# A change to a kernel

A Trainium2 kernel in Tile for eight cores. Each change is traced through the code before it is run; then its result is given, and at the end why.

## The inputs

From the reference program:

~~~python
D_MODEL = 1024
BATCH = 1
SEQ = 256
DEPTH = 2
CHUNK = 64
Q_BLOCK = 128
HEAD_DIM = 64
A_HEADS = 8
A_KV_HEADS = 2
A_WINDOW = 128
A_WINDOW_CHUNKS = A_WINDOW // CHUNK
B_HEADS = 8
FORGET_BIAS_INIT = 2.0
C_HEADS = D_MODEL // (2 * HEAD_DIM)
A_Q = A_HEADS * HEAD_DIM
A_KV = A_KV_HEADS * HEAD_DIM
B_W = B_HEADS * HEAD_DIM
EVEN_IN = A_Q + 2 * A_KV + 3 * B_W + B_HEADS
EVEN_MIX = A_Q + B_W
C_QK = 2 * C_HEADS * HEAD_DIM
C_V = C_HEADS * 2 * HEAD_DIM
ODD_IN = 2 * C_QK + C_V
D_FF = 2816
N_EXPERTS = 8
TOP_K = 2
D_FF_EXPERT = 3584
MOE_BLOCK = 256
N_EVEN = (DEPTH + 1) // 2
N_ODD = DEPTH // 2
ALPHA = (2.0 * DEPTH) ** 0.25
BETA = (8.0 * DEPTH) ** -0.25
LN_EPS = 1e-5
RMS_EPS = 1e-5
NEG_INF = -1e30
kernel_name = "hybrid_swa_fox_diffattn_moe_deepnorm"
_drawn_inputs = setup_float32
def setup_float32(seed: int = 0) -> dict:
    key = jax.random.key(0)
    ks = iter(jax.random.split(key, 32))
    def nrm(shape, scale):
        return scale * jax.random.normal(next(ks), shape, jnp.float32)
    D = D_MODEL
    return {
        "x": nrm((BATCH, SEQ, D), 1.0),
        "e_w_in": nrm((N_EVEN, D, EVEN_IN), D ** -0.5),
        "e_b_forget": FORGET_BIAS_INIT + nrm((N_EVEN, B_HEADS), 0.1),
        "e_sinks": nrm((N_EVEN, A_HEADS), 0.5),
        "e_w_out": nrm((N_EVEN, EVEN_MIX, D), BETA * EVEN_MIX ** -0.5),
        "e_ln1_g": 1.0 + nrm((N_EVEN, D), 0.02),
        "e_ln1_b": nrm((N_EVEN, D), 0.02),
        "e_w_gate": nrm((N_EVEN, D, D_FF), D ** -0.5),
        "e_w_up": nrm((N_EVEN, D, D_FF), D ** -0.5),
        "e_w_down": nrm((N_EVEN, D_FF, D), BETA * D_FF ** -0.5),
        "e_ln2_g": 1.0 + nrm((N_EVEN, D), 0.02),
        "e_ln2_b": nrm((N_EVEN, D), 0.02),
        "o_w_in": nrm((N_ODD, D, ODD_IN), D ** -0.5),
        "o_lambda_q1": nrm((N_ODD, HEAD_DIM), 0.1),
        "o_lambda_k1": nrm((N_ODD, HEAD_DIM), 0.1),
        "o_lambda_q2": nrm((N_ODD, HEAD_DIM), 0.1),
        "o_lambda_k2": nrm((N_ODD, HEAD_DIM), 0.1),
        "o_subln_g": 1.0 + nrm((N_ODD, 2 * HEAD_DIM), 0.02),
        "o_w_out": nrm((N_ODD, C_V, D), BETA * C_V ** -0.5),
        "o_ln1_g": 1.0 + nrm((N_ODD, D), 0.02),
        "o_ln1_b": nrm((N_ODD, D), 0.02),
        "o_w_router": nrm((N_ODD, D, N_EXPERTS), D ** -0.5),
        "o_w_gate": nrm((N_ODD, N_EXPERTS, D, D_FF_EXPERT), D ** -0.5),
        "o_w_up": nrm((N_ODD, N_EXPERTS, D, D_FF_EXPERT), D ** -0.5),
        "o_w_down": nrm((N_ODD, N_EXPERTS, D_FF_EXPERT, D), BETA * D_FF_EXPERT ** -0.5),
        "o_ln2_g": 1.0 + nrm((N_ODD, D), 0.02),
        "o_ln2_b": nrm((N_ODD, D), 0.02),
    }
def setup_float32(seed=0):
    import zlib
    import numpy as np
    out = dict(_drawn_inputs(seed))
    spreads = {}
    factors = {'e_b_forget': 64.0,
     'e_sinks': 8.0,
     'o_lambda_q1': 3.264,
     'o_lambda_k1': 5.007,
     'o_lambda_q2': 3.233,
     'o_lambda_k2': 4.407,
     'o_subln_g': 7.521,
     'o_ln2_g': 7.793,
     'o_ln2_b': 7.844}
    for name, (base, spread) in spreads.items():
        noise = np.random.default_rng([zlib.crc32(name.encode()), seed]).standard_normal(out[name].shape)
        drawn = base * np.exp(spread * noise) if base else spread * noise
        out[name] = __import__('jax').numpy.asarray(drawn.astype(out[name].dtype))
    for name, factor in factors.items():
        out[name] = (out[name] * factor).astype(out[name].dtype)
    return out
def setup_inputs():
    return {k: jnp.asarray(v).astype(jnp.bfloat16) for k, v in setup_float32(0).items()}
~~~

## The kernel

This version passes the check below. Parts that the changes do not touch are left out, as marked.

~~~python
import math
import ml_dtypes
import numpy as np
import concourse.bass as bass
from concourse import mybir
F32 = mybir.dt.float32
BF = mybir.dt.bfloat16
ACT = mybir.ActivationFunctionType
ALU = mybir.AluOpType
AX = mybir.AxisListType
RG = [list(range(8))]
# ... lines 12 to 17 stand in the diff
    return {
        "e_w_gate": (None, None, c),
        "e_w_up": (None, None, c),
        "e_w_down": (None, c, None),
        "o_w_gate": (None, None, None, c),
        "o_w_up": (None, None, None, c),
        "o_w_down": (None, None, c, None),
    }
def _tables():
    i = np.arange(128)[:, None]
    t = {}
    q = np.concatenate([np.zeros(128), np.ones(256)]).astype(int)
    k = np.concatenate([np.arange(128), np.arange(256)])
    qq = q[None, :] * 128 + i
    kk = k[None, :]
    dist = np.abs(qq - kk).astype(np.float32)
    cq, ck = qq // 64, kk // 64
    t["da"] = np.where((ck == cq) | (ck == cq - 1), -dist, NEG)
    t["dc"] = np.where(ck <= cq, -dist, NEG)
    t["mb"] = np.where(kk <= qq, 0.0, NEG)
    t["u0"] = (i <= kk).astype(np.float32)
    u1 = ((i + 128) <= kk).astype(np.float32)
    t["u1"] = u1[:, 256:384]
    t["id"] = np.eye(128, dtype=np.float32)
    sel = np.zeros((128, 2, 32), np.float32)
    for p in range(128):
# ... lines 44 to 89 stand in the diff
        wkk = st([128, 8, 128], BF, "wk")
# ... lines 91 to 158 stand in the diff
                cc.wait_inc(cc.sems[0], inc, acquire=[dst])
        def mm(o, l, r, start, stop, **kw):
            return nc.tensor.matmul(o, lhsT=l, rhs=r, start=start, stop=stop, **kw)
        def softmax_rows(S, extra=None):
            m = wk.tile([128, 2], F32, name="m")
            nc.vector.reduce_max(out=m[:, 0:1], in_=S[:, 0:128], axis=AX.X)
            nc.vector.reduce_max(out=m[:, 1:2], in_=S[:, 128:384], axis=AX.X)
            nb = wk.tile([128, 2], F32, name="nb")
            if extra is not None:
                nc.vector.tensor_scalar(out=nb[:], in0=m[:], scalar1=extra, scalar2=-0.125, op0=ALU.max, op1=ALU.mult)
            else:
                nc.vector.tensor_scalar(out=nb[:], in0=m[:], scalar1=-0.125, scalar2=None, op0=ALU.mult)
            l = wk.tile([128, 2], F32, name="l")
            P = wk.tile([128, 384], BF, name="P")
            nc.scalar.activation(P[:, 0:128], S[:, 0:128], ACT.Exp, bias=nb[:, 0:1], scale=0.125, accum_out=l[:, 0:1])
            nc.scalar.activation(P[:, 128:384], S[:, 128:384], ACT.Exp, bias=nb[:, 1:2], scale=0.125, accum_out=l[:, 1:2])
            return P, l, nb
        def transpose3(Pn):
            T = ps(BF)
            nc.tensor.transpose(T[:, 0:128], Pn[:, 0:128], ident)
            nc.tensor.transpose(T[:, 128:256], Pn[:, 128:256], ident)
            nc.tensor.transpose(T[:, 256:384], Pn[:, 256:384], ident)
# ... lines 181 to 191 stand in the diff
            mv = st([128, 2], F32, name + "m")
            nc.vector.tensor_copy(mv[:], pst[:, 0:2])
            m2 = st([128, 1], F32, name + "m2")
            nc.vector.scalar_tensor_tensor(out=m2[:], in0=mv[:, 0:1], scalar=mv[:, 0:1], in1=mv[:, 1:2], op0=ALU.mult, op1=ALU.subtract)
            nc.vector.tensor_scalar(out=m2[:], in0=m2[:], scalar1=-1.0, scalar2=EPS, op0=ALU.mult, op1=ALU.add)
            lnv = st([128, 1], F32, name + "lv")
# ... lines 198 to 211 stand in the diff
            T = ps(BF)
            nc.tensor.transpose(T[:, 0:128], y16[:, 0:128], ident)
            nc.tensor.transpose(T[:, 128:256], y16[:, 128:256], ident)
# ... lines 215 to 221 stand in the diff
            return g[:, :, k, :].rearrange("p r (b t) -> p b r t", b=2)
        def outproj(ot, w, name):
            og = st([128, 8, 32], BF, name + "og")
            exchange(og[:], ot[:], rearrange="R p (S x) -> S p R x")
            z = ps()
            for r in range(8):
                for q in range(4):
                    mm(z[q * 32:q * 32 + 32, 0:256], og[:, r, :], w[:, r, q * 256:(q + 1) * 256], r == 0, r == 7,
# ... lines 230 to 236 stand in the diff
                for q in range(4):
# ... lines 238 to 244 stand in the diff
        skf = st([128, 1], F32, "skf")
# ... lines 246 to 252 stand in the diff
                nc.tensor.transpose(T[:, k * 128:(k + 1) * 128], xs[:, b, k * 128:(k + 1) * 128], ident)
            Tv = T[:].rearrange("p (k t) -> p k t", k=8)
            nc.vector.tensor_copy(xT[:, 0:4, b * 128:(b + 1) * 128], Tv[:, 0:4])
# ... lines 256 to 262 stand in the diff
            for k in range(8):
                mm(pq[:, 0:256], wq_[:, k, :], mov(k), k == 0, k == 7)
            nc.vector.tensor_copy(qz_[0:64, 0], pq[0:64, 0:256])
            nc.scalar.copy(qz_[64:128, 1], pq[64:128, 0:256])
            pk = ps()
            for k in range(8):
                mm(pk[:, 0:256], wk_[:, k, :], mov(k), k == 0, k == 7)
            kk = st([128, 256], BF, name + "kk")
            nc.vector.tensor_copy(kk[:], pk[:, 0:256])
            v = st([128, 2, 128], BF, name + "v")
            pvs = []
            if stat is None:
                pv = ps()
                for k in range(8):
                    mm(pv[:, 0:256], wv_[:, k, :], mov(k), k == 0, k == 7)
                vt = st([128, 256], BF, name + "vt")
                nc.scalar.copy(vt[:], pv[:, 0:256])
                TV = ps(BF)
                for b in range(2):
                    nc.tensor.transpose(TV[:, b * 128:(b + 1) * 128], vt[:, b * 128:(b + 1) * 128], ident)
# ... lines 283 to 317 left out
        for c0, c1, kn in ((0, 128, 128), (128, 384, 256)):
# ... lines 319 to 325 left out
            mm(SB[:, c0:c1], lbc(llo, 0), tab("u0", c0, c1), False, True)
        ot = st([128, 256], BF, "ot")
        otv = ot[:].rearrange("p (s b t) -> p b s t", s=8, b=2)
        for hd, S in ((0, SA), (1, SB)):
            P, l, nb = softmax_rows(S, sk8[:, 0:1] if hd == 0 else None)
            if hd == 0:
                es = wk.tile([128, 2], F32, name="es")
                nc.scalar.activation(es[:], nb[:], ACT.Exp, bias=skf[:, 0:1])
                nc.vector.tensor_add(l[:], l[:], es[:])
            r = wk.tile([128, 2], F32, name="r")
            nc.vector.reciprocal(r[:], l[:])
            Pn = wk.tile([128, 384], BF, name="Pn")
            nc.vector.tensor_scalar(out=Pn[:, 0:128], in0=P[:, 0:128], scalar1=r[:, 0:1], scalar2=None, op0=ALU.mult)
            nc.vector.tensor_scalar(out=Pn[:, 128:384], in0=P[:, 128:384], scalar1=r[:, 1:2], scalar2=None, op0=ALU.mult)
            PT = transpose3(Pn)
            O = ps()
            mm(O[:, 0:128], v[:, 0], PT[:, 0:128], True, True)
            mm(O[:, 128:256], v[:, 0], PT[:, 128:256], True, False)
            mm(O[:, 128:256], v[:, 1], PT[:, 256:384], False, True)
            a, b = hd * 64, hd * 64 + 64
            nc.scalar.copy(otv[a:b], O[a:b, 0:256].rearrange("p (b s t) -> p b s t", b=2, s=8))
        z = outproj(ot, wo, "p0")
        x1f, x1b = layernorm(z[:, 0:256], xr[:], *ln["e_ln1"], "l1")
# ... lines 349 to 361 stand in the diff
            pgu = ps()
            for k in range(8):
                mm(pgu[0:n, 0:256], fg[:, k, m * 128:m * 128 + n], movT(x1T, k), k == 0, k == 7)
# ... lines 365 to 371 stand in the diff
                for m in range(3):
                    n = 128 if m < 2 else 96
                    mm(py[:], hT[0:n, m, b * 128:(b + 1) * 128], fd[0:n, m, h * 512:(h + 1) * 512], m == 0, m == 2)
                if h == 0:
                    nc.vector.tensor_copy(yp[:, b, h * 512:(h + 1) * 512], py[:])
# ... lines 377 to 382 stand in the diff
        nc.vector.tensor_mul(lp[:, 0], lamv[:, 0], lamv[:, 1])
        nc.vector.tensor_mul(lp[:, 1], lamv[:, 2], lamv[:, 3])
        ls = st([128, 2], F32, "ls")
        nc.vector.reduce_sum(out=ls[:], in_=lp[:], axis=AX.X)
        le = st([128, 2], F32, "le")
        nc.scalar.activation(le[:], ls[:], ACT.Exp)
        nlam = st([128, 1], F32, "nlam")
        nc.vector.tensor_sub(nlam[:], le[:, 1:2], le[:, 0:1])
        nc.vector.tensor_scalar(out=nlam[:], in0=nlam[:], scalar1=-LAM_INIT, scalar2=None, op0=ALU.add)
        sgf = st([128, 1], F32, "sgf")
        nc.vector.tensor_scalar(out=sgf[:], in0=sg[:], scalar1=1.0 - LAM_INIT, scalar2=None, op0=ALU.mult)
        kk, v, _ = qkv(lambda k: movT(x2T, k),
                       None,
                       wq1, wk1, wv1, 128, qz1, "c")
        Ps = []
        for i in range(2):
            S = ps()
            for c0, c1, kn in ((0, 128, 128), (128, 384, 256)):
                q0 = 0 if c0 == 0 else 128
                mm(S[:, c0:c1], sident[:], tab("dc", c0, c1), True, False)
                mm(S[:, c0:c1], qz1[:, i, q0:q0 + 128], kk[:, 0:kn], False, True)
            P, l, nb = softmax_rows(S)
            r = wk.tile([128, 2], F32, name="r")
# ... lines 406 to 412 left out
        for sl, j in ((slice(0, 128), 0), (slice(128, 384), 1)):
            nc.vector.tensor_scalar(out=Pa[:, sl], in0=P1[:, sl], scalar1=r1[:, j:j + 1], scalar2=None, op0=ALU.mult)
            nc.vector.scalar_tensor_tensor(out=Pn[:, sl], in0=P2[:, sl], scalar=r2[:, j:j + 1], in1=Pa[:, sl], op0=ALU.mult, op1=ALU.add)
        PT = transpose3(Pn)
        O = ps()
        mm(O[:, 0:128], PT[:, 0:128], v[:, 0], True, True)
        mm(O[:, 128:256], PT[:, 128:256], v[:, 0], True, False, skip_group_check=True)
        mm(O[:, 128:256], PT[:, 256:384], v[:, 1], False, True, skip_group_check=True)
        ss = st([128, 2], F32, "ss")
        oj = st([128, 256], F32, "oj")
        for b in range(2):
            nc.scalar.activation(oj[:, b * 128:(b + 1) * 128], O[:, b * 128:(b + 1) * 128], ACT.Square, accum_out=ss[:, b:b + 1])
        nc.vector.tensor_scalar(out=ss[:], in0=ss[:], scalar1=1.0 / 128.0, scalar2=EPS, op0=ALU.mult, op1=ALU.add)
        sl_ = st([128, 2], F32, "sl")
        nc.scalar.activation(sl_[:], ss[:], ACT.Ln)
        sr_ = st([128, 2], F32, "sr")
        nc.scalar.activation(sr_[:], sl_[:], ACT.Exp, scale=-0.5)
        on = st([128, 2, 128], BF, "on")
        for b in range(2):
            nc.vector.tensor_scalar(out=on[:, b], in0=O[:, b * 128:(b + 1) * 128], scalar1=sr_[:, b:b + 1], scalar2=None, op0=ALU.mult)
        T = ps(BF)
        for b in range(2):
            nc.tensor.transpose(T[:, b * 128:(b + 1) * 128], on[:, b], ident)
        ot1 = st([128, 256], BF, "ot1")
# ... lines 437 to 444 stand in the diff
        x3Tf = st([128, 2, 128], F32, "x3Tf")
        nc.vector.tensor_copy(x3Tf[:], TF[:, 0:256].rearrange("p (h c) -> p h c", h=2))
        wrf = st([128, 8, 8], F32, "wrf")
        nc.vector.tensor_copy(wrf[:], wr[:])
        pl = ps()
# ... lines 450 to 526 stand in the diff
                p0 = q * 32 + b * 16
                eng = nc.sync if (q * 2 + b) % 2 else nc.scalar
                eng.dma_start(out=out[0, b * 128:(b + 1) * 128, q * 256:(q + 1) * 256].rearrange("(r t) f -> t r f", r=8),
                              in_=og[p0:p0 + 16])
~~~

## The check

Each version is built for the chip and then run in the instruction-level simulator with its race detector on. The run must end, and the outputs must be finite and agree with the reference within bounds. A version can fail by a data race, a semaphore race, a deadlock, NaN or inf, wrong values, a read of memory that it has not written, or a refusal by the build. The simulator fills memory that was never written with NaN and refuses most reads of bytes that still belong to an earlier tile. Tile gives a tile its slot at its first write; tiles of one tag take their slots in the order in which the code first writes them, while other ready work may be reordered; a deadlock over slots is found when the kernel is built. The race detector takes semaphore waits and drains, with what follows from them, as order. Queue order serves between TensorE's matmuls and transposes, except in the row-tile case below; on another engine it does not order a compute instruction's write after an earlier compute instruction's read, whatever the distance. It also counts as data races, when nothing orders them, two engines on one PSUM bank and 32-partition quadrant, reads included; two matmuls from different row tiles of one tiling mode into one bank and quadrant; and two Pool instructions in which different Q7 cores both read or both write the same 16 partitions, the cores being counted from each operand's start partition. A wait on an engine's compute instruction covers its earlier compute instructions. Most reads of SBUF or PSUM bytes last written under another tensor's name are refused, padding included.

## Change 1, to the kernel above

~~~diff
--- before.py
+++ after.py
@@ -12,6 +12,7 @@
 ALPHA = 4.0 ** 0.25
 EPS = 1e-5
 NEG = -1e30
+DEPTH = 3
 LAM_INIT = 0.8 - 0.6 * math.exp(-0.3)
 def input_shard_spec():
     c = ("core_a", "core_b", "hbm")
@@ -44,46 +45,82 @@
         for b in range(2):
             sel[p, b, b * 16 + p % 16] = 1.0
     t["sel"] = sel.reshape(128, 64)
+    t["su"] = (i < np.arange(128)[None, :]).astype(np.float32)
+    t["one"] = np.ones((128, 128), np.float32)
     return t
 def kernel(tc, ins, outs):
     nc = tc.nc
     tabs = _tables()
-    order = ["id", "da", "dc", "mb", "u0", "u1", "sel"]
-    offs, off = {}, 0
-    for n in order:
-        offs[n] = (off, tabs[n].shape[1])
-        off += tabs[n].shape[1]
-    cbf = np.concatenate([tabs[n] for n in order], axis=1).astype(ml_dtypes.bfloat16)
-    cbf_d = nc.inline_tensor(cbf, name="cbf_table")
+    groups = (("id", "da", "mb", "u0", "u1", "sel"), ("dc", "su", "one"))
+    offs, widths, drams = {}, [], []
+    for gi, g in enumerate(groups):
+        off = 0
+        for n in g:
+            offs[n] = (gi, off, tabs[n].shape[1])
+            off += tabs[n].shape[1]
+        widths.append(off)
+        arr = np.concatenate([tabs[n] for n in g], axis=1).astype(ml_dtypes.bfloat16)
+        drams.append(nc.inline_tensor(arr, name=f"cbf_table{gi}"))
     p = np.arange(128)
     blk = ((p[:, None] % 32) == (p[None, :] % 32)).astype(np.float32) / 1024.0
     cf = np.concatenate([blk, np.eye(128, dtype=np.float32)], axis=1)
     cf_d = nc.inline_tensor(cf, name="cf_table")
     slopes = np.broadcast_to((8.0 * 2.0 ** -(np.arange(8) + 1.0))[:, None, None], (8, 128, 1)).astype(np.float32)
     sl_d = nc.inline_tensor(np.ascontiguousarray(slopes), name="slope_table")
+    io_d = nc.inline_tensor(np.broadcast_to(np.arange(512, dtype=np.float16), (128, 512)).copy(), name="iota_table")
+    scan_a = np.ones((128, 16), np.float32)
+    scan_a[:, 0] = 0
+    scan_a[:, 8] = 0
+    small = np.concatenate([np.broadcast_to(np.arange(8, dtype=np.float32), (128, 8)), scan_a], axis=1)
+    sm_d = nc.inline_tensor(np.ascontiguousarray(small), name="small_table")
     x_in = ins["x"]
     out = outs[0]
-    pid = nc.sync.partition_id()
     cnt = [0]
-    with tc.sbuf_pool(name="sb", bufs=1) as sb, tc.sbuf_pool(name="wk", bufs=2) as wk, \
-            tc.sbuf_pool(name="moe", bufs=1) as mw, tc.psum_pool(name="ps", bufs=8) as pp:
+    SYNC_DEP = mybir.DependencyInfo(mybir.DependencyClass.Sync, mybir.DependencyReason.DATA)
+    from contextlib import ExitStack
+    with ExitStack() as stk:
+        sb = stk.enter_context(tc.sbuf_pool(name="sb", bufs=1))
+        mw = stk.enter_context(tc.sbuf_pool(name="moe", bufs=4))
+        early = ExitStack()
+        eb = early.enter_context(tc.sbuf_pool(name="early", bufs=1, side="right"))
+        wk = early.enter_context(tc.sbuf_pool(name="wk", bufs=2, side="right"))
+        l0 = ExitStack()
+        ea_ = l0.enter_context(tc.sbuf_pool(name="layer0", bufs=1, side="right"))
+        cur = [ea_]
+        pp = early.enter_context(tc.psum_pool(name="ps", bufs=8))
         def ps(dt=F32):
             cnt[0] += 1
             return pp.tile([128, 512 if dt == F32 else 1024], dt, name=f"ps{cnt[0]}", tag="ps")
-        def st(shape, dt=F32, name=None):
+        def pt(pool, shape, dt, name, tag=None):
             cnt[0] += 1
-            return sb.tile(shape, dt, name=(name or "t") + str(cnt[0]))
+            nm = (name or "t") + str(cnt[0])
+            return pool.tile(shape, dt, name=nm, tag=tag or nm)
+        def st(shape, dt=F32, name=None, tag=None):
+            return pt(cur[0], shape, dt, name, tag)
+        def et(shape, dt=F32, name=None, tag=None):
+            return pt(eb, shape, dt, name, tag)
+        def gt(shape, dt=F32, name=None):
+            return pt(sb, shape, dt, name)
+        bulks = []
+        def bulk(o, i):
+            inst = nc.sync.dma_start(out=o, in_=i)
+            if len(bulks) >= DEPTH:
+                tc.add_manual_dep(inst.ins, bulks[-DEPTH].ins.name, SYNC_DEP, reason="bulk load depth")
+            bulks.append(inst)
+            return inst
         nc.scalar.preload_act_table_set("natural_log_exp_and_others")
-        cb = st([128, off], BF, "cb")
-        xs = st([128, 2, 1024], BF, "x")
+        pid = nc.sync.partition_id()
+        pida = nc.scalar.partition_id()
+        cbs = [gt([128, w], BF, "cb") for w in widths]
+        xs = st([128, 2, 1024], BF, "x", "xs")
         for b in range(2):
             nc.sync.dma_start(out=xs[:, b], in_=x_in[0, b * 128:(b + 1) * 128, :])
-        nc.sync.dma_start(out=cb[:], in_=cbf_d[:, :])
-        cfs = st([128, 256], F32, "cf")
-        slp = st([128, 1], F32, "slp")
+        nc.scalar.dma_start(out=cbs[0][:], in_=drams[0][:, :])
+        cfs = gt([128, 256], F32, "cf")
+        slp = gt([128, 1], F32, "slp")
         def tab(n, a=0, b=None):
-            o, w = offs[n]
-            return cb[:, o + a:o + (w if b is None else b)]
+            gi, o, w = offs[n]
+            return cbs[gi][:, o + a:o + (w if b is None else b)]
         ident = tab("id")
         w0 = ins["e_w_in"][0]
         wq = st([128, 8, 128], BF, "wq")
@@ -91,68 +128,87 @@
         wv = st([128, 8, 129], BF, "wv")
         def wslice(col, n):
             return w0[:, bass.ds(col, n)].rearrange("(k p) f -> p k f", p=128)
-        kvp = pid // 4
         with nc.allow_non_contiguous_dma(reason="head columns"):
             nc.sync.dma_start(out=wq[:, :, 0:64], in_=wslice(pid * 64, 64))
-            nc.sync.dma_start(out=wq[:, :, 64:128], in_=wslice(pid * 64 + 768, 64))
-            nc.sync.dma_start(out=wkk[:, :, 0:64], in_=wslice(kvp * 64 + 512, 64))
-            nc.sync.dma_start(out=wkk[:, :, 64:128], in_=wslice(pid * 64 + 1280, 64))
-            nc.sync.dma_start(out=wv[:, :, 0:64], in_=wslice(kvp * 64 + 640, 64))
-            nc.sync.dma_start(out=wv[:, :, 64:128], in_=wslice(pid * 64 + 1792, 64))
+            nc.scalar.dma_start(out=wq[:, :, 64:128], in_=wslice(pida * 64 + 768, 64))
+            nc.sync.dma_start(out=wkk[:, :, 0:64], in_=wslice(pid // 4 * 64 + 512, 64))
+            nc.scalar.dma_start(out=wkk[:, :, 64:128], in_=wslice(pida * 64 + 1280, 64))
+            nc.sync.dma_start(out=wv[:, :, 0:64], in_=wslice(pid // 4 * 64 + 640, 64))
+            nc.scalar.dma_start(out=wv[:, :, 64:128], in_=wslice(pida * 64 + 1792, 64))
             nc.sync.dma_start(out=wv[:, :, 128:129], in_=wslice(pid + 2304, 1))
             sk = st([128, 1], BF, "sk")
-            nc.sync.dma_start(out=sk[:], in_=ins["e_sinks"][0:1, bass.ds(pid, 1)].to_broadcast([128, 1]))
+            nc.scalar.dma_start(out=sk[:], in_=ins["e_sinks"][0:1, bass.ds(pida, 1)].to_broadcast([128, 1]))
             fbb = st([128, 1], BF, "fbb")
             nc.sync.dma_start(out=fbb[:], in_=ins["e_b_forget"][0:1, bass.ds(pid, 1)].to_broadcast([128, 1]))
-            nc.sync.dma_start(out=slp[:], in_=sl_d[bass.ds(pid, 1)].rearrange("o p x -> (o p) x"))
-        nc.sync.dma_start(out=cfs[:], in_=cf_d[:, :])
+            nc.scalar.dma_start(out=slp[:], in_=sl_d[bass.ds(pida, 1)].rearrange("o p x -> (o p) x"))
+        wo = st([128, 8, 1024], BF, "wo")
+        bulk(wo[0:64], ins["e_w_out"][0, 0:512].rearrange("(r p) f -> p r f", p=64))
+        bulk(wo[64:128], ins["e_w_out"][0, 512:1024].rearrange("(r p) f -> p r f", p=64))
+        xr = st([128, 256], BF, "xr")
+        for q in range(4):
+            nc.scalar.dma_start(out=xr[q * 32:q * 32 + 32, :],
+                                in_=x_in[0].rearrange("(b n) f -> b n f", b=2)[:, bass.ds(pida * 16, 16), q * 256:(q + 1) * 256])
+        nc.gpsimd.dma_start(out=cfs[:], in_=cf_d[:, :])
         blk4 = cfs[:, 0:128]
         identf = cfs[:, 128:256]
-        wo = st([128, 8, 1024], BF, "wo")
-        nc.sync.dma_start(out=wo[0:64], in_=ins["e_w_out"][0, 0:512].rearrange("(r p) f -> p r f", p=64))
-        nc.sync.dma_start(out=wo[64:128], in_=ins["e_w_out"][0, 512:1024].rearrange("(r p) f -> p r f", p=64))
-        xr = st([128, 256], BF, "xr")
-        for q in range(4):
-            for b in range(2):
-                nc.sync.dma_start(out=xr[q * 32 + b * 16:q * 32 + b * 16 + 16, :],
-                                  in_=x_in[0, bass.ds(pid * 16 + b * 128, 16), q * 256:(q + 1) * 256])
         def ln_load(n):
-            t = st([128, 256], BF, "ln")
-            for q in range(4):
-                nc.scalar.dma_start(out=t[q * 32:q * 32 + 32, :],
-                                    in_=ins[n][0:1, q * 256:(q + 1) * 256].to_broadcast([32, 256]))
+            t = gt([128, 256], BF, "ln")
+            src = ins[n][0].rearrange("(q j) -> q j", q=4).unsqueeze(1).to_broadcast([4, 32, 256])
+            nc.gpsimd.dma_start(out=t[:], in_=src)
             return t
         ln = {}
-        for n in ["e_ln1", "e_ln2", "o_ln1", "o_ln2"]:
+        for n in ["e_ln1", "e_ln2"]:
             ln[n] = (ln_load(n + "_g"), ln_load(n + "_b"))
-        fg = st([128, 8, 352], BF, "fg")
+        fg = st([128, 8, 352], BF, "fg", "fg")
         fu = st([128, 8, 352], BF, "fu")
         fd = st([128, 3, 1024], BF, "fd")
-        nc.sync.dma_start(out=fg[:], in_=ins["e_w_gate"][0].rearrange("(k p) f -> p k f", p=128))
-        nc.sync.dma_start(out=fu[:], in_=ins["e_w_up"][0].rearrange("(k p) f -> p k f", p=128))
-        nc.sync.dma_start(out=fd[:, 0:2], in_=ins["e_w_down"][0, 0:256].rearrange("(k p) f -> p k f", p=128))
-        nc.sync.dma_start(out=fd[0:96, 2], in_=ins["e_w_down"][0, 256:352])
+        bulk(fg[:], ins["e_w_gate"][0].rearrange("(k p) f -> p k f", p=128))
+        bulk(fu[:], ins["e_w_up"][0].rearrange("(k p) f -> p k f", p=128))
+        bulk(fd[:, 0:2], ins["e_w_down"][0, 0:256].rearrange("(k p) f -> p k f", p=128))
+        bulk(fd[0:96, 2], ins["e_w_down"][0, 256:352])
         w1 = ins["o_w_in"][0]
-        wq1 = st([128, 8, 128], BF, "wq1")
-        wk1 = st([128, 8, 128], BF, "wk1")
-        wv1 = st([128, 8, 128], BF, "wv1")
+        wq1 = et([128, 8, 128], BF, "wq1")
+        wk1 = et([128, 8, 128], BF, "wk1")
+        wv1 = et([128, 8, 128], BF, "wv1")
         def wslice1(col, n):
             return w1[:, bass.ds(col, n)].rearrange("(k p) f -> p k f", p=128)
-        nc.sync.dma_start(out=wq1[:, :, 0:64], in_=wslice1(pid * 64, 64))
-        nc.sync.dma_start(out=wq1[:, :, 64:128], in_=wslice1(pid * 64 + 512, 64))
-        nc.sync.dma_start(out=wk1[:, :, 0:64], in_=wslice1(pid * 64 + 1024, 64))
-        nc.sync.dma_start(out=wk1[:, :, 64:128], in_=wslice1(pid * 64 + 1536, 64))
-        nc.sync.dma_start(out=wv1[:], in_=wslice1(pid * 128 + 2048, 128))
-        wo1 = st([128, 8, 1024], BF, "wo1")
-        nc.sync.dma_start(out=wo1[:], in_=ins["o_w_out"][0].rearrange("(r p) f -> p r f", p=128))
-        lamv = st([128, 4, 64], BF, "lamv")
+        bulk(wq1[:, :, 0:64], wslice1(pid * 64, 64))
+        bulk(wq1[:, :, 64:128], wslice1(pid * 64 + 512, 64))
+        bulk(wk1[:, :, 0:64], wslice1(pid * 64 + 1024, 64))
+        bulk(wk1[:, :, 64:128], wslice1(pid * 64 + 1536, 64))
+        bulk(wv1[:], wslice1(pid * 128 + 2048, 128))
+        wo1 = et([128, 8, 1024], BF, "wo1")
+        for i in range(4):
+            bulk(wo1[:, 2 * i:2 * i + 2], ins["o_w_out"][0, 256 * i:256 * i + 256].rearrange("(r p) f -> p r f", p=128))
+        nc.gpsimd.dma_start(out=cbs[1][:], in_=drams[1][:, :])
+        lamv = et([128, 4, 64], BF, "lamv")
         for i, n in enumerate(["o_lambda_q1", "o_lambda_k1", "o_lambda_q2", "o_lambda_k2"]):
-            nc.scalar.dma_start(out=lamv[:, i], in_=ins[n][0:1, :].to_broadcast([128, 64]))
-        sg = st([128, 1], BF, "sg")
-        wr = st([128, 8, 8], BF, "wr")
+            nc.gpsimd.dma_start(out=lamv[:, i], in_=ins[n][0:1, :].to_broadcast([128, 64]))
+        sg = et([128, 1], BF, "sg")
+        wr = et([128, 8, 8], BF, "wr")
         with nc.allow_non_contiguous_dma(reason="small"):
-            nc.scalar.dma_start(out=sg[:], in_=ins["o_subln_g"][0].rearrange("(p o) -> p o", o=1))
-            nc.scalar.dma_start(out=wr[:], in_=ins["o_w_router"][0].rearrange("(k p) e -> p k e", p=128))
+            nc.gpsimd.dma_start(out=sg[:], in_=ins["o_subln_g"][0].rearrange("(p o) -> p o", o=1))
+            nc.gpsimd.dma_start(out=wr[:], in_=ins["o_w_router"][0].rearrange("(k p) e -> p k e", p=128))
+        for n in ["o_ln1", "o_ln2"]:
+            ln[n] = (ln_load(n + "_g"), ln_load(n + "_b"))
+        iota = gt([128, 512], mybir.dt.float16, "iota")
+        nc.gpsimd.dma_start(out=iota[:], in_=io_d[:, :])
+        smt = gt([128, 24], F32, "smt")
+        nc.gpsimd.dma_start(out=smt[:], in_=sm_d[:, :])
+        wts = {}
+        def moe_load(pool, e):
+            g = pool.tile([128, 8, 448], BF, name="mg")
+            u = pool.tile([128, 8, 448], BF, name="mu")
+            dn = pool.tile([128, 4, 1024], BF, name="md")
+            nc.gpsimd.memset(dn[0:64, 3], 0.0)
+            for hf in range(2):
+                bulk(g[:, hf * 4:hf * 4 + 4], ins["o_w_gate"][0, e].rearrange("(k p) f -> p k f", p=128)[:, hf * 4:hf * 4 + 4])
+                bulk(u[:, hf * 4:hf * 4 + 4], ins["o_w_up"][0, e].rearrange("(k p) f -> p k f", p=128)[:, hf * 4:hf * 4 + 4])
+            bulk(dn[:, 0:3], ins["o_w_down"][0, e, 0:384].rearrange("(k p) f -> p k f", p=128))
+            bulk(dn[64:128, 3], ins["o_w_down"][0, e, 384:448])
+            wts[e] = (g, u, dn)
+        for e in range(4):
+            moe_load(mw, e)
         def exchange(dst, src, **pat):
             with tc.collective(replica_groups=RG, shared_outs=[dst], sems=1) as cc:
                 inc = cc.remote_dma_broadcast_einops(dst, src, remote_sem=cc.sems[0], **pat)
@@ -181,11 +237,11 @@
             PT = wk.tile([128, 384], BF, name="PT")
             nc.vector.tensor_copy(PT[:], T[:, 0:384])
             return PT
-        def layernorm(z, resid, lg, lb, name, want32=True, out_bf=True):
-            zz = st([128, 256], F32, name + "z")
+        def layernorm(z, resid, lg, lb, name, want32=True, out_bf=True, keep=None, lnt=None):
+            zz = (lnt or et)([128, 256], F32, name + "z", "zz")
             s = st([128, 2], F32, name + "s")
             nc.vector.scalar_tensor_tensor(out=zz[:], in0=resid, scalar=ALPHA, in1=z, op0=ALU.mult, op1=ALU.add, accum_out=s[:, 0:1])
-            junk = st([128, 256], F32, name + "j")
+            junk = (lnt or et)([128, 256], F32, name + "j", "lj")
             nc.scalar.activation(junk[:], zz[:], ACT.Square, accum_out=s[:, 1:2])
             pst = ps()
             mm(pst[:, 0:2], blk4, s[:], True, True)
@@ -198,14 +254,14 @@
             nc.scalar.activation(lnv[:], m2[:], ACT.Ln)
             rs = st([128, 1], F32, name + "rs")
             nc.scalar.activation(rs[:], lnv[:], ACT.Exp, scale=-0.5)
-            t1 = st([128, 256], F32, name + "t1")
+            t1 = (lnt or et)([128, 256], F32, name + "t1", "lt")
             nc.vector.scalar_tensor_tensor(out=t1[:], in0=zz[:], scalar=mv[:, 0:1], in1=lg[:], op0=ALU.subtract, op1=ALU.mult)
             y16 = y32 = None
             if out_bf:
-                y16 = st([128, 256], BF, name + "yb")
+                y16 = (keep or et)([128, 256], BF, name + "yb")
                 nc.vector.scalar_tensor_tensor(out=y16[:], in0=t1[:], scalar=rs[:, 0:1], in1=lb[:], op0=ALU.mult, op1=ALU.add)
             if want32:
-                y32 = st([128, 256], F32, name + "yf")
+                y32 = (keep or et)([128, 256], F32, name + "yf")
                 nc.vector.scalar_tensor_tensor(out=y32[:], in0=t1[:], scalar=rs[:, 0:1], in1=lb[:], op0=ALU.mult, op1=ALU.add)
             return y32, y16
         def to_T(y16, name):
@@ -215,7 +271,7 @@
             pay = st([128, 8, 32], BF, name + "pay")
             nc.vector.tensor_copy(pay[:].rearrange("p (q h) t -> p h q t", h=2),
                                   T[:, 0:256].rearrange("p (h q t) -> p h q t", h=2, q=4))
-            g = st([128, 8, 8, 32], BF, name + "g")
+            g = st([128, 8, 8, 32], BF, name + "g", "xT")
             exchange(g[:], pay[:], repeat="R p k t -> S p R k t")
             return g
         def movT(g, k):
@@ -230,7 +286,7 @@
                        tile_position=(0, q * 32))
             return z
         def reduce_tokens(yp, name):
-            r = st([128, 2, 1024], BF, name + "r")
+            r = st([128, 2, 1024], BF, name + "r", "fg")
             exchange(r[:], yp[:], rearrange="R (S t) b f -> S (R t) b f")
             z = ps()
             for b in range(2):
@@ -238,7 +294,7 @@
                     mm(z[q * 32:q * 32 + 32, 0:256], tab("sel", b * 32, b * 32 + 32), r[:, b, q * 256:(q + 1) * 256],
                        b == 0, b == 1, tile_position=(0, q * 32))
             return z
-        sident = st([128, 128], BF, "sid")
+        sident = et([128, 128], BF, "sid")
         nc.vector.tensor_scalar(out=sident[:], in0=ident, scalar1=slp[:, 0:1], scalar2=None, op0=ALU.mult)
         sk8 = st([128, 1], F32, "sk8")
         nc.vector.tensor_scalar(out=sk8[:], in0=sk[:], scalar1=8.0, scalar2=None, op0=ALU.mult)
@@ -246,7 +302,7 @@
         nc.vector.tensor_copy(skf[:], sk[:])
         fbf = st([128, 1], F32, "fbf")
         nc.vector.tensor_copy(fbf[:], fbb[:])
-        xT = st([128, 8, 256], BF, "xT")
+        xT = st([128, 8, 256], BF, "xT", "xT")
         for b in range(2):
             T = ps(BF)
             for k in range(8):
@@ -256,7 +312,7 @@
             nc.scalar.copy(xT[:, 4:8, b * 128:(b + 1) * 128], Tv[:, 4:8])
         qz = st([128, 2, 256], BF, "qz")
         nc.gpsimd.memset(qz[:], 0.0)
-        qz1 = st([128, 2, 256], BF, "qz1")
+        qz1 = et([128, 2, 256], BF, "qz1")
         nc.gpsimd.memset(qz1[:], 0.0)
         def qkv(mov, stat, wq_, wk_, wv_, vcols, qz_, name):
             pq = ps()
@@ -349,13 +405,8 @@
         x1T = to_T(x1b, "x1")
         def swiglu_h(hdst, pg, pu, n):
             e = wk.tile([128, 256], F32, name="se")
-            nc.scalar.activation(e[0:n], pg, ACT.Exp, scale=-1.0)
-            nc.vector.tensor_scalar(out=e[0:n], in0=e[0:n], scalar1=1.0, scalar2=None, op0=ALU.add)
-            r = wk.tile([128, 256], F32, name="sr")
-            nc.vector.reciprocal(r[0:n], e[0:n])
-            s = wk.tile([128, 256], F32, name="ss")
-            nc.vector.tensor_mul(s[0:n], r[0:n], pg)
-            nc.vector.tensor_mul(hdst, s[0:n], pu)
+            nc.scalar.activation(e[0:n], pg, ACT.Silu)
+            nc.vector.tensor_mul(hdst, e[0:n], pu)
         hT = st([128, 3, 256], BF, "hT")
         for m in range(3):
             n = 128 if m < 2 else 96
@@ -365,7 +416,7 @@
             for k in range(8):
                 mm(pgu[0:n, 256:512], fu[:, k, m * 128:m * 128 + n], movT(x1T, k), k == 0, k == 7, skip_group_check=True)
             swiglu_h(hT[0:n, m], pgu[0:n, 0:256], pgu[0:n, 256:512], n)
-        yp = st([128, 2, 1024], BF, "yp")
+        yp = st([128, 2, 1024], BF, "yp", "xs")
         for b in range(2):
             for h in range(2):
                 py = ps()
@@ -377,6 +428,11 @@
                 else:
                     nc.scalar.copy(yp[:, b, h * 512:(h + 1) * 512], py[:])
         z = reduce_tokens(yp, "f0")
+        cur[0] = eb
+        l0.close()
+        mw2 = stk.enter_context(tc.sbuf_pool(name="moe2", bufs=2, reuse_waits="tile"))
+        for e in (4, 5):
+            moe_load(mw2, e)
         x2f, x2b = layernorm(z[:, 0:256], x1f[:], *ln["e_ln2"], "l2")
         x2T = to_T(x2b, "x2")
         lp = st([128, 2, 64], F32, "lp")
@@ -437,8 +493,7 @@
         nc.scalar.activation(ot1[:].rearrange("p (s b t) -> p b s t", s=8, b=2),
                              T[:, 0:256].rearrange("p (b s t) -> p b s t", b=2, s=8), ACT.Copy, scale=sgf[:, 0:1])
         z = outproj(ot1, wo1, "p1")
-        x3f, x3b = layernorm(z[:, 0:256], x2f[:], *ln["o_ln1"], "l3")
-        x3T = to_T(x3b, "x3")
+        x3f, x3b = layernorm(z[:, 0:256], x2f[:], *ln["o_ln1"], "l3", keep=gt)
         TF = ps()
         nc.tensor.transpose(TF[:, 0:128], x3f[:, 0:128], identf)
         nc.tensor.transpose(TF[:, 128:256], x3f[:, 128:256], identf)
@@ -450,77 +505,199 @@
         for k in range(8):
             q, h = k // 2, k % 2
             mm(pl[0:32, 0:8], x3Tf[:, h, q * 32:(q + 1) * 32], wrf[:, k, :], k == 0, k == 7)
-        lg32 = st([32, 8], F32, "lg32")
+        lg32 = gt([32, 8], F32, "lg32")
         nc.vector.tensor_copy(lg32[:], pl[0:32, 0:8])
-        lg = st([128, 2, 8], F32, "lg")
-        exchange(lg[:], lg32[:], repeat="R (b t) e -> S (R t) b e", sizes=dict(b=2, t=16))
-        W = st([128, 2, 8], BF, "W")
-        iota8 = st([128, 8], F32, "iota8")
+        lg = gt([128, 2, 8], F32, "lg")
+        x3g = gt([128, 2, 4, 256], BF, "x3g")
+        with tc.collective(replica_groups=RG, shared_outs=[x3g[:], lg[:]], sems=2) as cc:
+            inc = 0
+            for q in range(4):
+                inc += cc.remote_dma_broadcast_einops(x3g[:, :, q], x3b[q * 32:q * 32 + 32, :], remote_sem=cc.sems[0],
+                                                      repeat="R (b t) j -> S (R t) b j", sizes=dict(b=2, t=16))
+            i2 = cc.remote_dma_broadcast_einops(lg[:], lg32[:], remote_sem=cc.sems[1],
+                                                repeat="R (b t) e -> S (R t) b e", sizes=dict(b=2, t=16))
+            cc.wait_inc(cc.sems[1], i2, acquire=[lg[:]])
+            cc.wait_inc(cc.sems[0], inc, acquire=[x3g[:]])
+        early.close()
+        mt = stk.enter_context(tc.sbuf_pool(name="mt", bufs=1, reuse_waits="tile"))
+        mk = stk.enter_context(tc.sbuf_pool(name="mk", bufs=2, reuse_waits="tile"))
+        zp = stk.enter_context(tc.psum_pool(name="zp", bufs=1, reuse_waits="tile"))
+        for e in (6, 7):
+            moe_load(mw, e)
+        Z = [zp.tile([128, 4, 256], F32, name=f"Z{i}") for i in range(4)]
+        for i, t in enumerate(Z):
+            nc.vector.memset(t[:], 0.0)
+        zi = [0]
+        def zt():
+            zi[0] += 1
+            return Z[(zi[0] - 1) % 4]
+        def rt(shape, dt, name, tag=None):
+            return pt(mt, shape, dt, name, tag)
+        mx = rt([128, 2, 8], F32, "mx")
+        ix = rt([128, 2, 8], mybir.dt.uint32, "ix")
+        for b in range(2):
+            nc.vector.max_with_indices(mx[:, b], ix[:, b], lg[:, b])
+        ixf = rt([128, 2, 2], F32, "ixf")
+        nc.vector.tensor_copy(ixf[:], ix[:, :, 0:2])
+        m01 = rt([128, 2, 2, 8], F32, "m01")
+        nc.vector.tensor_tensor(out=m01[:].rearrange("p b k e -> p (b k) e"),
+                                in0=smt[:, 0:8].unsqueeze(1).to_broadcast([128, 4, 8]),
+                                in1=ixf[:].rearrange("p b k -> p (b k)").unsqueeze(2).to_broadcast([128, 4, 8]), op=ALU.is_equal)
+        M = rt([128, 2, 8], BF, "M")
+        nc.vector.tensor_tensor(out=M[:], in0=m01[:, :, 0], in1=m01[:, :, 1], op=ALU.add)
+        inc_ = rt([128, 16], F32, "inc")
+        nc.vector.tensor_tensor_scan(inc_[:], smt[:, 8:24], M[:].rearrange("p b e -> p (b e)"), 0.0, ALU.mult, ALU.add)
+        M2 = rt([128, 2, 8], BF, "M2")
+        nc.vector.tensor_sub(M2[:].rearrange("p b e -> p (b e)"), inc_[:], M[:].rearrange("p b e -> p (b e)"))
+        rp = zt()
+        su, one = tab("su"), tab("one")
+        rpf = rp[:].rearrange("p a b -> p (a b)")
+        def acc(c, terms):
+            for i, (l, r) in enumerate(terms):
+                mm(rpf[:, c:c + 8], l, r, i == 0, i == len(terms) - 1)
+        cntt = [(one, M[:, 0]), (one, M[:, 1])]
+        stt = [(one, M2[:, 0]), (one, M2[:, 1])]
+        acc(32, cntt)
+        acc(40, stt)
+        acc(0, [(su, M[:, 0])])
+        acc(8, [(one, M[:, 0]), (su, M[:, 1])])
+        acc(16, [(su, M[:, 0])] + stt)
+        acc(24, [(one, M[:, 0]), (su, M[:, 1])] + stt)
+        rv = rt([128, 48], F32, "rv")
+        nc.vector.tensor_copy(rv[:], rpf[:, 0:48])
+        ireg = rt([1, 16], mybir.dt.int32, "ireg")
+        nc.vector.tensor_scalar(out=ireg[:, 0:8], in0=rv[0:1, 32:40], scalar1=1.0, scalar2=None, op0=ALU.max)
+        nc.vector.tensor_copy(ireg[:, 8:16], rv[0:1, 40:48])
+        rk = rt([128, 2, 8], F32, "rk")
+        rkf = rk[:].rearrange("p b e -> p (b e)")
+        nc.vector.scalar_tensor_tensor(out=rkf, in0=rv[:, 0:16], scalar=1.0, in1=M[:].rearrange("p b e -> p (b e)"), op0=ALU.add, op1=ALU.mult)
+        nc.vector.tensor_scalar(out=rkf, in0=rkf, scalar1=-1.0, scalar2=None, op0=ALU.add)
+        d = rt([128, 2], F32, "d")
+        nc.vector.tensor_sub(d[:], mx[:, :, 1], mx[:, :, 0])
+        ed = rt([128, 2], F32, "ed")
+        nc.scalar.activation(ed[:], d[:], ACT.Exp)
+        gk = rt([128, 2, 2], F32, "gk")
+        nc.vector.tensor_scalar(out=gk[:, :, 0], in0=ed[:], scalar1=1.0, scalar2=None, op0=ALU.add)
+        nc.vector.reciprocal(gk[:, :, 0], gk[:, :, 0])
+        nc.vector.tensor_mul(gk[:, :, 1], gk[:, :, 0], ed[:])
+        pr = rt([128, 2, 2, 8], F32, "pr")
+        nc.vector.tensor_tensor(out=pr[:], in0=m01[:], in1=rv[:, 16:32].rearrange("p (b e) -> p b e", b=2).unsqueeze(2).to_broadcast([128, 2, 2, 8]), op=ALU.mult)
+        pk = rt([128, 4], F32, "pk")
+        nc.vector.reduce_sum(out=pk[:], in_=pr[:].rearrange("p b k e -> p (b k) e"), axis=AX.X)
+        ysA = rt([128, 4, 768], BF, "ysA")
+        ysB = rt([128, 4, 768], BF, "ysB")
+        sils = [rt([128, 2, 256], BF, f"sil{i}") for i in range(2)]
+        for t in sils:
+            nc.gpsimd.memset(t[:], 0.0)
+        Xs = {}
+        def gather(e):
+            nP = nc.tensor.value_load(ireg[0:1, e:e + 1], min_val=1, max_val=256)
+            sP = nc.tensor.shape_register(e)
+            nc.tensor.move_shape([sP], [[(1, nP)]])
+            nA = nc.scalar.value_load(ireg[0:1, e:e + 1], min_val=1, max_val=256)
+            sA = nc.scalar.shape_register(e)
+            nc.scalar.move_shape([sA], [[(1, nA), (256, 2)]])
+            nD = nc.vector.value_load(ireg[0:1, e:e + 1], min_val=1, max_val=256)
+            sD = nc.vector.shape_register(e)
+            nc.vector.move_shape([sD], [[(1, nD), (256, 2)]])
+            P = mk.tile([128, 2, 256], BF, name="Pe")
+            for b in range(2):
+                nc.vector.tensor_scalar(out=P[:, b], in0=iota[:, 0:256], scalar1=rk[:, b, e:e + 1], scalar2=None, op0=ALU.is_equal)
+            xe = mk.tile([128, 8, 256], BF, name="xe")
+            for hf in range(2):
+                zx = zt()
+                for k4 in range(4):
+                    k = hf * 4 + k4
+                    q, h = k // 2, k % 2
+                    for b in range(2):
+                        mm(zx[:, k4].shape_from_register(sP), x3g[:, b, q, h * 128:(h + 1) * 128],
+                           P[:, b].shape_from_register(sP), b == 0, b == 1, skip_group_check=True)
+                for j in range(2):
+                    o_, i_ = xe[:, hf * 4 + j * 2:hf * 4 + j * 2 + 2], zx[:, j * 2:j * 2 + 2]
+                    if hf == 0:
+                        nc.scalar.activation(o_.shape_from_register(sA), i_.shape_from_register(sA), ACT.Copy)
+                    else:
+                        nc.vector.tensor_copy(o_.shape_from_register(sD), i_.shape_from_register(sD))
+            Xs[e] = (xe, sP, sA)
+        hs = {}
+        def gateup(e):
+            xe, sP, sA = Xs[e]
+            g, u, dn = wts[e]
+            h = mk.tile([128, 4, 256], BF, name="h")
+            for mp in range(2):
+                zg = zt()
+                for j in range(2):
+                    mc = min((mp * 2 + j) * 128, 320)
+                    for w, o in ((g, j), (u, 2 + j)):
+                        for k in range(8):
+                            mm(zg[:, o].shape_from_register(sP), w[:, k, mc:mc + 128],
+                               xe[:, k].shape_from_register(sP), k == 0, k == 7, skip_group_check=True)
+                s_ = sils[mp][:]
+                nc.scalar.activation(s_.shape_from_register(sA), zg[:, 0:2].shape_from_register(sA), ACT.Silu)
+                nc.vector.tensor_mul(h[:, mp * 2:mp * 2 + 2], s_, zg[:, 2:4])
+            hs[e] = h
+        def down(e):
+            xe, sP, sA = Xs[e]
+            g, u, dn = wts[e]
+            h = hs[e]
+            oA = nc.scalar.value_load(ireg[0:1, 8 + e:9 + e], min_val=0, max_val=512)
+            oD = nc.vector.value_load(ireg[0:1, 8 + e:9 + e], min_val=0, max_val=512)
+            for hf in range(2):
+                zy = zt()
+                for k4 in range(4):
+                    k = hf * 4 + k4
+                    for m in range(4):
+                        mm(zy[:, k4].shape_from_register(sP), dn[:, m, k * 128:(k + 1) * 128],
+                           h[:, m].shape_from_register(sP), m == 0, m == 3, skip_group_check=True)
+                if hf == 0:
+                    nc.scalar.copy(ysA[:, :, bass.ds(oA, 256)], zy[:])
+                else:
+                    nc.vector.tensor_copy(ysB[:, :, bass.ds(oD, 256)], zy[:])
+        gather(0)
         for e in range(8):
-            nc.gpsimd.memset(iota8[:, e:e + 1], float(e))
-        for b in range(2):
-            mx = st([128, 8], F32, "mx")
-            ix = st([128, 8], mybir.dt.uint32, "ix")
-            nc.vector.max_with_indices(mx[:], ix[:], lg[:, b])
-            ixf = st([128, 2], F32, "ixf")
-            nc.vector.tensor_copy(ixf[:], ix[:, 0:2])
-            d = st([128, 1], F32, "d")
-            nc.vector.tensor_sub(d[:], mx[:, 1:2], mx[:, 0:1])
-            ed = st([128, 1], F32, "ed")
-            nc.scalar.activation(ed[:], d[:], ACT.Exp)
-            g0 = st([128, 1], F32, "g0")
-            nc.vector.tensor_scalar(out=g0[:], in0=ed[:], scalar1=1.0, scalar2=None, op0=ALU.add)
-            nc.vector.reciprocal(g0[:], g0[:])
-            g1 = st([128, 1], F32, "g1")
-            nc.vector.tensor_mul(g1[:], g0[:], ed[:])
-            m0 = st([128, 8], F32, "m0")
-            m1 = st([128, 8], F32, "m1")
-            nc.vector.tensor_scalar(out=m0[:], in0=iota8[:], scalar1=ixf[:, 0:1], scalar2=g0[:, 0:1], op0=ALU.is_equal, op1=ALU.mult)
-            nc.vector.tensor_scalar(out=m1[:], in0=iota8[:], scalar1=ixf[:, 1:2], scalar2=g1[:, 0:1], op0=ALU.is_equal, op1=ALU.mult)
-            nc.vector.tensor_add(W[:, b], m0[:], m1[:])
-        wts = []
-        for e in range(8):
-            g = mw.tile([128, 8, 448], BF, name="mg")
-            u = mw.tile([128, 8, 448], BF, name="mu")
-            dn = mw.tile([112, 4, 1024], BF, name="md")
-            for hf in range(2):
-                nc.sync.dma_start(out=g[:, hf * 4:hf * 4 + 4], in_=ins["o_w_gate"][0, e].rearrange("(k p) f -> p k f", p=128)[:, hf * 4:hf * 4 + 4])
-                nc.sync.dma_start(out=u[:, hf * 4:hf * 4 + 4], in_=ins["o_w_up"][0, e].rearrange("(k p) f -> p k f", p=128)[:, hf * 4:hf * 4 + 4])
-                nc.sync.dma_start(out=dn[:, hf * 2:hf * 2 + 2], in_=ins["o_w_down"][0, e].rearrange("(k p) f -> p k f", p=112)[:, hf * 2:hf * 2 + 2])
-            wts.append((g, u, dn))
-        accs = [st([128, 2, 1024], F32, "acc")]
-        for e in range(8):
-            g, u, dn = wts[e]
-            pg_ = ps()
-            for b in range(2):
-                mm(pg_[:, b * 128:(b + 1) * 128], W[:, b, e:e + 1].to_broadcast([128, 128]), ident, True, True, skip_group_check=True)
-            gb = wk.tile([128, 256], F32, name="gb")
-            nc.scalar.copy(gb[:], pg_[:, 0:256])
-            hm = wk.tile([112, 4, 256], BF, name="hm")
-            for m in range(4):
-                pgu = ps()
-                for k in range(8):
-                    mm(pgu[0:112, 0:256], g[:, k, m * 112:(m + 1) * 112], movT(x3T, k), k == 0, k == 7)
-                for k in range(8):
-                    mm(pgu[0:112, 256:512], u[:, k, m * 112:(m + 1) * 112], movT(x3T, k), k == 0, k == 7, skip_group_check=True)
-                ht = wk.tile([112, 256], F32, name="ht")
-                swiglu_h(ht[:], pgu[0:112, 0:256], pgu[0:112, 256:512], 112)
-                nc.vector.tensor_mul(hm[:, m], ht[:], gb[0:112])
-            for b in range(2):
-                for h in range(2):
-                    py = ps()
-                    for m in range(4):
-                        mm(py[:], hm[:, m, b * 128:(b + 1) * 128], dn[:, m, h * 512:(h + 1) * 512], m == 0, m == 3)
-                    a_ = accs[0][:, b, h * 512:(h + 1) * 512]
-                    if e == 0:
-                        nc.vector.tensor_copy(a_, py[:])
-                    else:
-                        nc.vector.tensor_add(a_, a_, py[:])
-        ym = st([128, 2, 1024], BF, "ym")
-        nc.vector.tensor_copy(ym[:], accs[0][:])
+            gateup(e)
+            if e < 7:
+                gather(e + 1)
+            down(e)
+        G = rt([128, 4, 256], BF, "G")
+        zg = zt()
+        zgb = zg[:].rearrange("p a b -> p (a b)").bitcast(BF)
+        for b in range(2):
+            e0 = mk.tile([128, 512], BF, name="e0")
+            nc.vector.tensor_scalar(out=e0[:], in0=iota[:], scalar1=pk[:, 2 * b:2 * b + 1], scalar2=gk[:, b, 0:1], op0=ALU.is_equal, op1=ALU.mult)
+            e1 = mk.tile([128, 512], BF, name="e1")
+            nc.vector.tensor_scalar(out=e1[:], in0=iota[:], scalar1=pk[:, 2 * b + 1:2 * b + 2], scalar2=gk[:, b, 1:2], op0=ALU.is_equal, op1=ALU.mult)
+            nc.vector.tensor_add(e0[:], e0[:], e1[:])
+            for c in range(4):
+                nc.tensor.transpose(zgb[:, c * 256 + b * 128:c * 256 + b * 128 + 128], e0[:, c * 128:(c + 1) * 128], ident)
+        nc.scalar.copy(G[:].rearrange("p c t -> p (c t)"), zgb[:, 0:1024])
+        yt = rt([128, 4, 1024], BF, "yt")
+        zc = [zt(), zt()]
+        for c in range(4):
+            zz = zc[c // 2][:].rearrange("p a b -> p (a b)").bitcast(BF)[:, (c % 2) * 1024:(c % 2) * 1024 + 1024]
+            for k in range(8):
+                ysx = ysA if k < 4 else ysB
+                nc.tensor.transpose(zz[:, k * 128:(k + 1) * 128], ysx[:, k % 4, c * 128:(c + 1) * 128], ident)
+            if c % 2:
+                nc.scalar.copy(yt[:, c], zz)
+            else:
+                nc.vector.tensor_copy(yt[:, c], zz)
+        ym = rt([128, 2, 1024], BF, "ym")
+        for b in range(2):
+            zo = zt()
+            zof = zo[:].rearrange("p a b -> p (a b)")
+            for hh in range(2):
+                for c in range(4):
+                    mm(zof[:, hh * 512:hh * 512 + 512], G[:, c, b * 128:(b + 1) * 128], yt[:, c, hh * 512:hh * 512 + 512], c == 0, c == 3)
+                if hh:
+                    nc.scalar.copy(ym[:, b, 512:1024], zof[:, 512:1024])
+                else:
+                    nc.vector.tensor_copy(ym[:, b, 0:512], zof[:, 0:512])
+        ps = lambda dt=F32: zt()[:].rearrange("p a b -> p (a b)")
+        st = rt
         z = reduce_tokens(ym, "m")
-        _, y4 = layernorm(z[:, 0:256], x3f[:], *ln["o_ln2"], "l4", want32=False)
-        og = st([128, 8, 256], BF, "og")
+        _, y4 = layernorm(z[:, 0:256], x3f[:], *ln["o_ln2"], "l4", want32=False, keep=rt, lnt=rt)
+        og = rt([128, 8, 256], BF, "og")
         exchange(og[:], y4[:], repeat="R p f -> S p R f")
         for q in range(4):
             for b in range(2):
~~~

### Trace

1. Diff in order.
   - New `DEPTH`, tables `su`/`one`, and `cbf` split in two tensors; fp16 `iota` and `small` tables.
   - Pools: `sb`, `moe` (bufs 4) on one side; `early`, `wk`, `layer0` on the right.
   - `bulk` adds a Sync edge to the third load back; loads move to scalar and gpsimd; `ln_load` and `xr` become one DMA per tile or quarter.
   - `moe_load` pads `md` to 128 rows. Tags `xs`, `fg`, `xT`, `zz`, `lj`, `lt` are shared.
   - SwiGLU uses `Silu`.
   - `l0.close()`, `mw2`; one collective with two semaphores for `x3g` and `lg`; `early.close()`, then `mt`, `mk`, `zp`.
   - Dense experts become routed ones with shape registers and four PSUM tiles `Z`.

2. Space at the start, bytes per partition.
   - `moe`: (7168+7168+8192)*4 = 90112. `sb`: tables 2944+1280, `cf` 1024, `slp` 32, eight ln 4096, `iota` 1024, `smt` 96, x3 1536, `lg32`/`lg` 96, `x3g` 4096 = 16224.
   - `early`: weights 22528; `lamv`, `sg`, `wr` 672; three scratch 3072; l1 and l2 outputs 3072; `sident`, `qz1` 1280; later `st` tiles about 11040: 41664. `wk`: about 10048.
   - `layer0`: about 54600 with about 1 KB assumed for the forget-gate tiles in unprinted lines.
   - Sum about 212600 against about 212800 (about 208 KiB). It fits narrowly; the unprinted lines prevent an exact total.

3. Space at the end.
   - `sb`+`moe` 106336, `mw2` 45056.
   - `mt`: smalls 992, `ysA`/`ysB` 12288, `sil` 2048, `G` 2048, `yt` 8192, `ym` 4096, `r` 4096, scratch 3072, LN smalls 160, `y4` 512, `og` 4096 = 41600. `mk`: 2*(1024+4096+2048+1024+1024) = 18432.
   - Sum 211424, which is about 1400 below the limit. PSUM: four tiles of 4 KiB are exactly 16 KiB.

4. Shared tags. `xT` goes to the x1 gather after its qkv reads; `fg` goes to `r` after `mm(pgu[0:n, 0:256], fg...)`; `yp` takes `xs` after the transposes. Could a faster core write the slot early? `exchange` declares `shared_outs=[dst]`, and a collective sends ready signals to its peers, so a peer's write follows the release here.

5. Expert slots. Experts 0–3 fill `moe`, 4–5 use `mw2`, 6–7 need the slots of 0 and 1. `nc.gpsimd.memset(dn[0:64, 3], 0.0)` for expert 6 is written before the Pool memsets of `sils`, which `gateup(0)` needs, and `down(0)` must release the slot. Is that a cycle on Pool? It would be one if Pool kept source order. The `sils` tags are other tags and are ready, so they may go ahead while the expert 6 memset has no slot. The Sync queue holds only the remaining bulk loads and the final stores behind, none of which expert 0 needs. The `bulk` edges point backwards only, so no cycle arises there.

6. Routing. `small` makes `scan_a` zero at 0 and 8, so `inc_` is an inclusive count per token half and `M2` the exclusive one. `acc(40, stt)` then sums to the number of slots in lower experts. `su` as lhsT gives ranks, with half 1 adding all of half 0. The counts total 512. `rk = (rank+1)*M - 1` leaves -1 for unselected tokens, never equal to an iota value. fp16 holds 0..511 exactly.

7. Accumulation groups in `rp`. Six column groups lie in one bank, each closed before the next opens, so a start clears only bits of finished sums. In `zx[:, k4]`, the pairs b=0, b=1 are adjacent; in `gateup`, each eight-step group ends before the next starts. No open group is cleared.

8. Uninitialised columns. With n < 256, matmuls write n columns. `nc.vector.tensor_mul(h..., s_, zg[:, 2:4])` reads all 256: `s_` was zeroed by the `sils` memset and `zg` by the `Z` memset, later finite stale values. `xe` beyond n is never written, and every read of it carries `sP`. `h` is wholly written. `zy` is read whole, also covered by the memset.

9. Placement. `ysA[:, :, bass.ds(oA, 256)]` starts at most at 512, ending at 768, the width. Expert e writes stale columns past its n, and expert e+1 starts at offset+n and overwrites them; an empty expert runs with n=1 but keeps its offset, so the next overwrites it. Is WAW order kept? Each of `ysA` and `ysB` is written by one engine, and Tile tracks the tile. Columns 0..511 end up valid for c = 0..3.

10. Padding of the fourth chunk. `mc` is 0, 128, 256, 320. The last chunk repeats features 320–383 in rows 0–63, and `dn[0:64, 3]` is zero there; rows 64–127 take 384–447. The sum is right.

11. PSUM banks. Gate sits in bank 0 of a `Z` tile and up in bank 1; ScalarE reads bank 0, VectorE bank 1. In `zc`, even c is bank 0 on VectorE, odd c bank 1 on ScalarE. `zof` halves are also separate banks. The Trainium skill's PSUM page allows different banks concurrently; same-tile conflicts are left to Tile.

12. Transposes. `zgb` outputs are 128 bf16 wide at even offsets, so each pair is an aligned word as the skill's PSUM page requires. The 1024 bf16 are one bank. One-hot times gate on the transposed side gives `G` [slot, token]; `yt` [slot, feature]; the contraction over four chunks yields `ym`.

13. Names. `x3g` partition is R*16+t with b free, matching tokens b*128+R*16+t and the `P` rows; k = 2q+h matches the weight rows. `st = rt` and `ps = lambda` rebind names that `layernorm` and `reduce_tokens` close over, so the tail uses live pools; `lnt=rt` replaces `et`.

14. DMA shapes. `ln_load` copies a [4, 32, 256] source into a [128, 256] tile, and `xr` a [2, 16, 256] source into [32, 256]. Counts and order agree; whether the builder wants equal ranks the printed lines do not show. The Trainium skill does not say.

15. Weighing. No certain fault appears. The open risks are the narrow space, the rank mismatch in the two DMAs and the slot wait of step 5. The riskiest new access is the full-width read of partially written `zg`, closed by `nc.vector.memset(t[:], 0.0)` over each `Z`. The forecast is a pass; the likeliest failure otherwise would be a build refusal.

Verdict before the run: it passes the check (chance of passing: 68 in 100).

### Result

The version passed the check.

## Why change 1 passed

A near version read memory that it had not written, or went out of bounds:

~~~text
concourse.bass_interp.WorkerFailure: Worker process crashed during simulation: 1 (exit code 1), 2 (exit code 1), 3 (exit code 1), 4 (exit code 1), 5 (exit code 1), 6 (exit code 1), 7 (exit code 1), 8 (exit code 1)
Worker 1 raised RuntimeError: Attempt to read data for psum tensor Z3_866 (id: 42) accessed memory that's potentially conflicting with
- ps39_259 (line 93, id: 2)
- ps81_515 (line 93, id: 18)
- ps108_638 (line 93, 
~~~

From that version to this one:

~~~diff
--- before.py
+++ after.py
@@ -526,4 +526,6 @@
             moe_load(mw, e)
         Z = [zp.tile([128, 4, 256], F32, name=f"Z{i}") for i in range(4)]
+        for i, t in enumerate(Z):
+            nc.vector.memset(t[:], 0.0)
         zi = [0]
         def zt():
~~~

The place most easily broken is the full-width read of PSUM tiles whose matmuls write only `n` columns through `sP`. `nc.vector.tensor_mul(h[:, mp * 2:mp * 2 + 2], s_, zg[:, 2:4])` reads all 256 columns of each chunk, and the copies from `zy[:]` do too. The `zx` copies are limited by `sA` or `sD`.

The rule comes from the check and the message: most reads of bytes that still belong to an earlier tile are refused. `zp` takes PSUM that the `ps` tiles held. `zt()` gives tile 0 to `rp`, 1 and 2 to `gather(0)`, and 3 to the first `zg` of `gateup(0)`. The near version's message names `Z3_866` against `ps39_259`, `ps81_515` and `ps108_638`. That fits this `tensor_mul`, likely the refused read, since the message names no instruction. The only added lines are the loop with `nc.vector.memset(t[:], 0.0)`, which writes every column of all four tiles first.

What the unused columns hold does not reach the output: `down` reads `h` under `sP`, and surplus columns in `ysA` and `ysB` are overwritten by the next expert or lie past 512. On a chip the near version would probably only carry unused stale numbers; that was not run.

The trace in hindsight. Step 8 decided it: it found the whole read of `zg[:, 2:4]` and closed it with the memset, the very lines the near version lacked.

A count in step 2 is off: "about 54600 with about 1 KB assumed". The printed `layer0` tiles alone come to 54,112 bytes, or 54,624 if the left-out `qkv` call of layer 0 also makes `vt`; with 54,112 the sum without the forget-gate tiles is about 212,200, narrowly under about 212,800.

Step 2 rested partly on left-out lines, and step 5 partly on how the builder may reorder Pool work. The pass settles the space, the slot wait of step 5 and the unequal ranks of step 14 for the build and simulator only.

To carry over. When matmul widths become register-held, check every engine read of the PSUM result: one that ignores the register needs every column that it reads written beforehand, here by a memset after the pool takes over earlier tiles' banks.
